# A change to a kernel

A Trainium2 kernel in raw Bass. Each change is traced through the code before it is run; then its result is given, and at the end why.

## The inputs

From the reference program:

~~~python
D_MODEL = 1024
BATCH = 1
SEQ = 256
DEPTH = 1
GLA_HEADS = 4
GLA_DK = D_MODEL // 2 // GLA_HEADS
GLA_DV = D_MODEL // GLA_HEADS
GLA_QK_W = GLA_HEADS * GLA_DK
GLA_V_W = GLA_HEADS * GLA_DV
GLA_GATE_RANK = 16
GLA_GATE_NORMALIZER = 16.0
GLA_LOG_GATE_MIN = -0.5
GLA_CHUNK = 64
SWA_HEADS = 8
SWA_KV_HEADS = 2
SWA_HEAD_DIM = 128
SWA_Q_W = SWA_HEADS * SWA_HEAD_DIM
SWA_KV_W = SWA_KV_HEADS * SWA_HEAD_DIM
SWA_WINDOW = 128
SWA_BLOCK = 128
ROPE_THETA = 10000.0
D_FF = -(-8 * D_MODEL // (3 * 256)) * 256
NORM_EPS = 1e-6
IN_SPLITS = (GLA_QK_W, GLA_QK_W, GLA_V_W, GLA_V_W, GLA_GATE_RANK, GLA_GATE_RANK,
             SWA_Q_W, SWA_KV_W, SWA_KV_W, D_MODEL, D_MODEL)
D_IN = sum(IN_SPLITS)
DEPTH_2 = 2
MLA_HEADS = 4
QK_NOPE = 128
QK_ROPE = 64
V_HEAD = 128
Q_RANK = 384
KV_RANK = 256
Q_BLOCK = 128
HG_HEADS = 4
HG_KEY = 128
HG_VAL = 128
HG_CHUNK = 64
MLA_WIDTH = MLA_HEADS * V_HEAD
HG_WIDTH = HG_HEADS * HG_VAL
HG_FDIM = HG_HEADS * HG_KEY
DENSE_FF = 2816
TOP_K = 2
def setup_inputs(seed=0):
    out = dict(first_inputs(seed))
    for name, value in second_inputs(seed + 1).items():
        if name != "x":
            out[name + "_2"] = value
    return out
def setup_inputs(seed=0):
    import zlib
    import numpy as np
    out = dict(_drawn_inputs(seed))
    spreads = {}
    factors = {'gla_gate_bias_fwd': 4.422,
     'gla_gate_bias_bwd': 2.817,
     'gla_out_norm_g': 3.125,
     'swa_q_norm_g': 3.329,
     'swa_k_norm_g': 4.454,
     'swa_sinks': 8.0,
     'q_a_norm_2': 5.192,
     'kv_a_norm_2': 4.609,
     'hg_lower_bounds_2': 8.0,
     'hg_out_norm_2': 4.821,
     'ffn_norm_2': 3.601}
    for name, (base, spread) in spreads.items():
        noise = np.random.default_rng([zlib.crc32(name.encode()), seed]).standard_normal(out[name].shape)
        drawn = base * np.exp(spread * noise) if base else spread * noise
        out[name] = __import__('jax').numpy.asarray(drawn.astype(out[name].dtype))
    for name, factor in factors.items():
        out[name] = (out[name] * factor).astype(out[name].dtype)
    return out
~~~

## The kernel

This version passes the check below. Parts that the changes do not touch are left out, as marked.

~~~python
from contextlib import ExitStack
import numpy as np
import concourse.bass as bass
from concourse import mybir
from concourse.bass import IndirectOffsetOnAxis
ALU = mybir.AluOpType
ACT = mybir.ActivationFunctionType
F32 = mybir.dt.float32
F32R = mybir.dt.float32r
I32 = mybir.dt.int32
U32 = mybir.dt.uint32
AX_X = mybir.AxisListType.X
P = 128
TOKENS = 256
T = TOKENS // P
D = 1024
# ... lines 17 to 19 left out
GLA_HEADS, GLA_DK, GLA_DV, GLA_RANK = 4, 128, 256, 16
SWA_HEADS, SWA_KV, HD, WINDOW = 8, 2, 128, 128
D_FF = 2816
Q_RANK, KV_RANK, ROPE = 384, 256, 64
MLA_HEADS, NOPE, V_HEAD = 4, 128, 128
HG_HEADS = 4
EXPERTS, EXPERT_FF = 8, 3584
LEVELS = [64, 32, 16, 8, 4, 2, 1]
LN_F_FLOOR = float(np.log(1e-30))
SLOT = 2048
SUB = 1024
BUFFERS = 4
SLOTS = 7
DENSE_SLOTS = 4
CAP = 128
MAX_ROUNDS = -(-TOKENS // CAP)
FF_STEP = 512
MOE_STEPS = EXPERT_FF // FF_STEP
MOE_LOADS = 3 * MOE_STEPS * 2
MOE_SUBS = 2 * MOE_LOADS
FF_UNIT = 256
# ... lines 41 to 47 left out
CONST_WORDS = 0
# ... lines 49 to 55 left out
    half = HD // 2
# ... lines 57 to 59 left out
    tiles = lambda a: a.reshape(T, P, -1).transpose(1, 0, 2).reshape(P, -1)
# ... lines 61 to 76 left out
    def told(name):
        counts[name] = counts.get(name, 0) + 1
        return counts[name]
# ... lines 80 to 82 left out
    def add(name, weight, start, width, k=KD):
# ... lines 84 to 138 left out
def build(nc, A, out):
# ... lines 140 to 165 left out
        down = A[f"{weight}_down"].rearrange("(k p) n -> p k n", p=P)
# ... lines 167 to 179 left out
    for j, (_, _, piece) in enumerate(subs):
# ... lines 181 to 187 left out
    USED0, HI0, LO0 = len(subs), made["w_hi_ready"], made["w_lo_by_vector"]
    load_freed = {}
    for j, (i, _, piece) in enumerate(subs):
        load_freed[i] = lo_count[j] if piece is not None else ("w_used", j + 1)
    with ExitStack() as ctx:
        sems = {}
        def sem(name):
            if name not in sems:
                sems[name] = ctx.enter_context(nc.semaphore(name))
            return sems[name]
# ... lines 198 to 206 left out
        const_sb = sb("const_sb", CONST_WORDS)
        level_masks = ctx.enter_context(nc.sbuf_tensor("level_masks", [P, (len(LEVELS) + 1) * P], I32))
        small = sb("small_sb", 304)
        more = sb("more_sb", 256 + 256)
        bank = [ctx.enter_context(nc.psum_tensor(f"bank{i}", [P, 512], F32)) for i in range(8)]
        gemm_bank, pair_bank = bank[0:4], bank[4:8]
        def work(at, words):
            assert at + words <= WORK
            at += DENSE_SLOTS * SLOT + SCRATCH
            return arena[:, at:at + words]
# ... lines 217 to 221 left out
        def piece_of(view, piece):
            axis, start, size = piece
# ... lines 224 to 226 left out
        def raw(j):
            i, _, piece = subs[j]
# ... lines 229 to 241 left out
        def tiles(ap, t=T):
            return ap.rearrange("p (t n) -> p t n", t=t)
        def over(ap, position, size):
            ap = ap.unsqueeze(position)
            shape = list(ap.shape)
            shape[position] = size
            return ap.to_broadcast(shape)
        le, ge, gt, lt, ident, ones = (const(c) for c in ("le", "ge", "gt", "lt", "ident", "ones"))
# ... lines 250 to 252 left out
        log_lb, log_rest = const_sb[:, lb_at:lb_at + 512], const_sb[:, lb_at + 512:lb_at + 1024]
        iota, inv_freq = const("iota"), const("inv_freq")
# ... lines 255 to 260 stand in the diff
        head_ms, head_rinv = tiny(20), tiny(20)
        row_max, sink_exp, row_sum, row_rec = tiny(16), tiny(16), tiny(16), tiny(16)
        sinks = tiny(SWA_HEADS)
        position = tiny(T).bitcast(I32)
# ... lines 265 to 317 left out
        mix, n_o = h, tiles(n_bT)
        n_c_junk = scratch(4096 + 512, 1024)
# ... lines 320 to 339 stand in the diff
        expert_parts = [("gate", 0), ("up", 0)]
        for s in range(1, MOE_STEPS):
            expert_parts += [("gate", s), ("up", s), ("down", s - 1)]
        expert_parts.append(("down", MOE_STEPS - 1))
# ... lines 344 to 364 left out
        def _(sp):
            for half in range(2):
                cols = slice(half * 512, (half + 1) * 512)
                sp.dma_start(x[:, :, cols], A["x"].rearrange("a (t p) d -> p (a t) d", p=P)[:, :, cols]) \
                    .then_inc(sem(f"x_landed{half}"), 16)
            for i, (src, k, width) in enumerate(loads):
                if i >= DENSE_SLOTS:
                    sp.wait_ge(sem(load_freed[i - DENSE_SLOTS][0]), load_freed[i - DENSE_SLOTS][1])
                sp.dma_start(slot(slot_of[i], k, width), src).then_inc(sem(f"landed{slot_of[i]}"), 16)
            def load(e, i):
                sp.dma_start(slot(i % SLOTS, *expert_shape(i)), expert_source(i, e)) \
                    .then_inc(sem(f"expert_landed{i % SLOTS}"), 16)
            def freed(it, i):
                sp.wait_ge(sem("w_lo_by_vector"), it * MOE_SUBS + (LO0 + 2 * i + 2))
# ... lines 379 to 403 stand in the diff
                    sp.wait_ge(sem(load_freed[last][0]), load_freed[last][1])
# ... lines 405 to 411 stand in the diff
                with sp.Fori(1, rounds) as r:
                    for i in range(SLOTS):
# ... lines 414 to 420 stand in the diff
                    .then_inc(sem("stored"), 16)
            sp.wait_ge(sem("stored"), 16 * T)
        @block.gpsimd
        def _(pool):
            def column(dst, vec):
                pool.dma_start(dst, vec.rearrange("(k p) -> p k", p=P)).then_inc(sem("small_landed"), 16)
            def rows(dst, src, name="small_landed"):
                pool.dma_start(dst, src).then_inc(sem(name), 16)
# ... lines 429 to 446 left out
            for j, (_, _, piece) in enumerate(subs):
                if piece is not None and lo_count[j][0] == "w_lo_by_gpsimd":
# ... lines 449 to 451 left out
                    pool.tensor_tensor(buffer(w_lo_sb, j, k, n), w, buffer(w_hi_sb, j, k, n).bitcast(F32),
                                       ALU.subtract).then_inc(sem("w_lo_by_gpsimd"), 1)
            pool.wait_ge(sem("expert_gain_landed"), 16)
# ... lines 455 to 474 stand in the diff
            def three_passes(out, still, moving, start, stop):
                pe.matmul(out, still[0], moving[0], start=start, stop=False)
                pe.matmul(out, still[0], moving[1], start=False, stop=False)
                return pe.matmul(out, still[1], moving[0], start=False, stop=stop)
            def gemm(name, left=None, between={}):
                first, end = span[name]
# ... lines 481 to 495 left out
                    mm.then_inc(sem("w_used"), 1)
# ... lines 497 to 499 left out
            def whole_gemm(name, left):
                i = subs[span[name][0]][0]
                _, k_tiles, width = loads[i]
# ... lines 503 to 510 left out
                mm.then_inc(sem("w_used"), 1)
# ... lines 512 to 516 left out
            def transpose_all(name, source, k_tiles, first=0, ready={}, banks=None):
                for i in banks or range(-(-k_tiles // 2)):
# ... lines 519 to 521 left out
                    for k in range(2 * i, min(2 * i + 2, k_tiles)):
                        for t in range(T):
                            at = (k % 2) * TOKENS + t * P
                            tr = pe.transpose(b[:, at:at + P], source(k, t), ident)
# ... lines 526 to 528 left out
            def transpose_heads(name, a):
                for t in range(T):
                    b = pair(name, t)
                    for i in range(4):
                        tr = pe.transpose(b[:, i * P:(i + 1) * P], a[:, t, i * P:(i + 1) * P], ident)
# ... lines 534 to 661 left out
                def down(u, last):
                    pe.wait_ge(sem(f"{tag}_hid"), u + 1)
                    hid = [tiles(a[u % 2]) for a in (hid_hi, hid_lo)]
                    first = span[f"{tag}_down{u}"][0]
                    for i in range(2):
                        pe.wait_ge(sem(lo_count[first + i][0]), lo_count[first + i][1])
                        w = [buffer(a, first + i, 1, D) for a in (w_hi_sb, w_lo_sb)]
                        for half in range(2):
                            for t in range(T):
                                mm = three_passes(sum_bank(tag, half, t)[:, :],
                                                  [a[:, i, t * P:(t + 1) * P] for a in hid],
                                                  [a[:, 0, half * 512:(half + 1) * 512] for a in w],
                                                  u == 0 and i == 0, last and i == 1)
                            if last and i == 1 and half == 0:
                                mm.then_inc(sem("half_done"), 1)
                        mm.then_inc(sem("w_used"), 1)
# ... lines 678 to 691 left out
                            mm.then_inc(sem("w_used"), 1)
# ... lines 693 to 830 left out
            for t in range(T):
                tr = pe.transpose(b[:, t * EXPERTS:(t + 1) * EXPERTS], e_logitT[:, t * P:(t + 1) * P],
# ... lines 833 to 842 left out
            y_bank, misc = pair_bank[0:2], pair_bank[2:4]
            def take_rows(number):
                pe.wait_ge(sem("e_rows_landed"), number * 16)
                for i in range(2):
                    for k in range(4 * i, 4 * i + 4):
                        tr = pe.transpose(gemm_bank[2 + i][:, (k % 4) * CAP:(k % 4 + 1) * CAP],
                                          e_rows[:, k * P:(k + 1) * P], ident[0:CAP, 0:CAP])
                    tr.then_inc(sem("e_gathered"), 1)
            def gather():
                pe.wait_ge(sem("e_placed"), T)
                for i in range(2):
                    for k in range(4 * i, 4 * i + 4):
                        for t in range(T):
# ... lines 856 to 862 stand in the diff
                def into_hidden(kind, s):
                    b = gemm_bank[2 * (s % 2) + (kind == "up")]
                    for i in range(4):
                        w = piece(part_end[kind, s] - 4 + i)
# ... lines 867 to 869 left out
                        mm.then_inc(sem("w_used"), 1)
                def turn(s):
                    pe.wait_ge(sem("e_hid_ready"), it * MOE_STEPS + s + 1)
                    for i in range(4):
# ... lines 874 to 885 stand in the diff
                            mm = three_passes(y_bank[half][0:CAP, :], [a[:, i, :] for a in hid],
                                              [a[:, 0, half * 512:(half + 1) * 512] for a in w],
                                              s == 0 and i == 0, last)
                            if last and half == 0:
                                mm.then_inc(sem("e_y0_done"), 1)
                        mm.then_inc(sem("w_used"), 1)
# ... lines 892 to 894 left out
                for s in range(MOE_STEPS - 1):
# ... lines 896 to 921 stand in the diff
            def link(instruction):
                instruction.then_inc(sem("scalar_step"), 1)
                act.wait_ge(sem("scalar_step"), told("scalar_step"))
            act.dma_start(ident, A["const_table"][:, 0:P]).then_inc(sem("first_landed"), 16)
# ... lines 926 to 928 left out
            def squares(quarters, ready, name):
                for q in quarters:
                    half, t = divmod(q, T)
                    act.wait_ge(sem(ready[q][0]), ready[q][1])
                    cols = slice(half * 512, (half + 1) * 512)
# ... lines 934 to 942 stand in the diff
                squares(range(T), quarters, f"ss_{tag}")
                act.activation(root, ones[:, 0:T], ACT.Sqrt)
                split_to(span[gemms[1]][1] + BUFFERS)
# ... lines 946 to 951 left out
            def expert_split(it, pieces):
                for j in pieces:
                    i = j // 2
                    if j % 2 == 0:
                        act.wait_ge(sem(f"expert_landed{i % SLOTS}"),
                                    it * (16 * MOE_LOADS // SLOTS) + 16 * (i // SLOTS + 1))
                    act.wait_ge(sem("w_used"), it * MOE_SUBS + (USED0 + j - BUFFERS + 1))
                    act.activation(expert_buffer(w_hi_sb, j), expert_piece(j % MOE_SUBS), ACT.Copy) \
                        .then_inc(sem("w_hi_ready"), 1)
            def gathered_hi(number):
                for i in range(2):
                    act.wait_ge(sem("e_gathered"), number * 2 + i + 1)
                    act.activation(e_hi[:, 4 * i:4 * i + 4, :], tiles(gemm_bank[2 + i][:, 0:4 * CAP], 4), ACT.Copy) \
                        .then_inc(sem("e_hi_ready"), 1)
# ... lines 966 to 973 left out
                            act.wait_ge(sem("w_used"), j - BUFFERS + 1)
                        act.activation(buffer(w_hi_sb, j, *w.shape[1:]), w, ACT.Copy).then_inc(sem("w_hi_ready"), 1)
                    split[0] = j + 1
            def evacuate(name, parts):
                split_to(span[name][1] + BUFFERS)
                act.wait_ge(sem("w_used"), span[name][1])
                for t in range(T):
                    j = gemm_at[name] + t
                    todo = parts(t)
                    for n, (dst, lo, hi, func, scale) in enumerate(todo):
                        ins = act.activation(dst, gemm_bank[j % 4][:, lo:hi], func, scale=scale)
# ... lines 985 to 1053 left out
            def ffn(tag):
                for u in range(FFN_UNITS):
                    gate_end = span[f"{tag}_gate{u}"][1]
                    split_to(gate_end + BUFFERS)
                    act.wait_ge(sem("f_scaled"), FFN_UNITS * (tag == "f2") + u + 1)
                    if u >= 2:
# ... lines 1060 to 1065 stand in the diff
                .then_inc(sem("bounds_landed"), 16)
# ... lines 1067 to 1079 stand in the diff
            act.activation(rope_cos[:, :, 0:32], rope_cos[:, :, 0:32], ACT.Sin).then_inc(sem("sines"), 1)
            act.wait_ge(sem("sines"), told("sines"))
            for l in range(2):
# ... lines 1083 to 1117 left out
                def level_exp(n):
                    half = LEVELS[n - 1]
                    E = n_E[n % 2].rearrange("p (n s c) -> p n s c", s=2, c=half)
                    X = n_X[n % 2].rearrange("p (n s c) -> p n s c", s=2, c=half)
# ... lines 1122 to 1169 left out
            act.activation(root, ones[:, 0:T], ACT.Exp)
            for t in range(T):
                act.activation(h[:, t, :], x[:, t, :], ACT.Identity, scale=rinv[:, t:t + 1]).then_inc(sem("e_scaled"), 1)
# ... lines 1173 to 1179 stand in the diff
                    finished(("gate", s))
                    act.activation(e_silu[s % 2], gemm_bank[2 * (s % 2)][0:CAP, :], ACT.Silu) \
                        .then_inc(sem("e_silu_ready"), 1)
                def hidden_hi(s):
                    act.wait_ge(sem("e_hid_turned"), it * MOE_STEPS + s + 1)
                    act.activation(hid_hi[s % 2], misc_bank[s % 2][:, 0:4 * CAP], ACT.Copy) \
                        .then_inc(sem("e_hid_hi"), 1)
                at = BUFFERS
                for s in range(MOE_STEPS):
# ... lines 1189 to 1240 stand in the diff
            def link(instruction):
                instruction.then_inc(sem("vector_step"), 1)
                dve.wait_ge(sem("vector_step"), told("vector_step"))
# ... lines 1244 to 1248 left out
            def copy_out(name, i, dst, rows=P, width=512):
                dve.tensor_copy(dst, bank_of(name, i)[0:rows, 0:width]).then_inc(sem("pair_read"), 1)
                dve.wait_ge(sem("pair_read"), told("pair_read"))
            def mul(dst, one, two, name="vector_step"):
                dve.tensor_tensor(dst, one, two, ALU.mult).then_inc(sem(name), 1)
                dve.wait_ge(sem(name), told(name))
            def mean(dst, src, count, name):
                dve.tensor_scalar(dst, src, 1.0 / count, EPS, ALU.mult, ALU.add).then_inc(sem(name), 1)
                dve.wait_ge(sem(name), told(name))
# ... lines 1258 to 1263 left out
            def split_out(name, gain=None, banks=range(KD // 2), pieces=0):
                for i in banks:
# ... lines 1266 to 1271 left out
                    else:
                        mul(hi, b, over(gain[:, k], 2, TOKENS))
                        for n in range(2):
                            ins = dve.scalar_tensor_tensor(lo[:, n, :], b[:, n, :], gain[:, 2 * i + n:2 * i + n + 1],
# ... lines 1276 to 1280 left out
            def expert_lo(it, pieces):
                for j in pieces:
                    dve.wait_ge(sem("w_hi_ready"), it * MOE_SUBS + (HI0 + j + 1))
                    dve.tensor_tensor(expert_buffer(w_lo_sb, j), expert_piece(j % MOE_SUBS),
                                      expert_buffer(w_hi_sb, j).bitcast(F32), ALU.subtract) \
                        .then_inc(sem("w_lo_by_vector"), 1)
# ... lines 1287 to 1296 left out
            def mean_square(tag):
                if f"ss_{tag}_halves" in by_halves:
                    dve.wait_ge(sem("gemm_read"), by_halves[f"ss_{tag}_halves"])
                    dve.wait_ge(sem(f"ss_{tag}"), T)
# ... lines 1301 to 1311 stand in the diff
                split_out(f"hT_{tag}", gain_T[tag])
                mean_square(tag)
# ... lines 1314 to 1322 left out
            dve.tensor_scalar(rinv_q, rinv, GLA_DK ** -0.5, None, ALU.mult).then_inc(sem("rinv_q_ready"), 1)
# ... lines 1324 to 1451 left out
                dve.wait_ge(sem("w_used"), span[gemms[1]][1])
# ... lines 1453 to 1463 left out
                    dve.wait_ge(sem("w_used"), gate_end)
                    mul(tiles(f_gate[u % 2]), tiles(gemm_bank[2 * (u % 2)][:, :]), row, "f_scaled")
                    lo_to(min(up_end + BUFFERS, ffn_range[tag][1]))
                    dve.wait_ge(sem("w_used"), up_end)
# ... lines 1468 to 1478 left out
                        dve.wait_ge(sem("w_used"), ffn_range[tag][1])
# ... lines 1480 to 1511 left out
            for l in range(2):
# ... lines 1513 to 1651 left out
                for t in range(T):
# ... lines 1653 to 1655 left out
                    part = row_max[:, t * MLA_HEADS:(t + 1) * MLA_HEADS]
# ... lines 1657 to 1680 left out
            for t in range(T):
                ins = dve.tensor_scalar(e_logit[:, t, :], b[:, t * EXPERTS:(t + 1) * EXPERTS], rinv[:, t:t + 1], None,
# ... lines 1683 to 1694 left out
            dve.tensor_tensor(e_mask, e_oh0, e_oh1, ALU.add).then_inc(sem("e_mask_ready"), 1)
# ... lines 1696 to 1703 left out
            link(dve.scalar_tensor_tensor(e_base, over(iota[:, 0:EXPERTS], 1, T), float(MAX_ROUNDS * CAP),
                                          tiles(b[:, 0:16]), ALU.mult, ALU.add))
            dve.scalar_tensor_tensor(e_pos, e_mask, -far, tiles(b[:, 0:16]), ALU.mult, ALU.add) \
                .then_inc(sem("pair_read"), 1)
# ... lines 1708 to 1719 stand in the diff
                    link(dve.tensor_scalar(e_cntx[:, 1:2], e_cnt, float(n * CAP), None, ALU.is_gt))
# ... lines 1721 to 1738 stand in the diff
                    dve.tensor_tensor(e_hid[s % 2], e_silu[s % 2], gemm_bank[2 * (s % 2) + 1][0:CAP, :], ALU.mult) \
                        .then_inc(sem("e_hid_ready"), 1)
                def hidden_lo(s):
                    dve.wait_ge(sem("e_hid_hi"), it * MOE_STEPS + s + 1)
                    dve.tensor_tensor(hid_lo[s % 2], pair_bank[2 + s % 2][:, 0:4 * CAP], hid_hi[s % 2].bitcast(F32),
                                      ALU.subtract).then_inc(sem("e_hid_split"), 1)
                at = BUFFERS
                for s in range(MOE_STEPS):
                    if s >= 1:
                        until = part_end["gate", s] + BUFFERS + 1
                        expert_lo(it, range(at, until))
                        hidden_lo(s - 1)
                        at = until
                    until = part_end["up", s] + BUFFERS
# ... lines 1753 to 1789 stand in the diff
                dve.scalar_tensor_tensor(x[:, t, :], x[:, t, :], rinv[:, t:t + 1], fin_gain, ALU.mult, ALU.mult) \
                    .then_inc(sem("result"), 1)
_OUTS = [((1, TOKENS, D), "float32")]
def kernel(**inputs):
# ... lines 1794 to 1798 left out
    for name, value in {**inputs, "const_table": table, "level_masks": masks}.items():
        a = np.ascontiguousarray(value)
        arrays[f"in_{name}"] = a
        A[name] = nc.dram_tensor(f"in_{name}", a.shape, mybir.dt.from_np(a.dtype), kind="ExternalInput").ap()
# ... lines 1803 to 1807 left out
    for part in ("gate", "up", "down"):
# ... lines 1809 to 1816 left out
~~~

## The check

Each version is built for the chip and then run in the instruction-level simulator with its race detector on. The run must end, and the outputs must be finite and agree with the reference within bounds. A version can fail by a data race, a semaphore race, a deadlock, NaN or inf, wrong values, a read of memory that it has not written, or a refusal by the build. The simulator fills memory that was never written with NaN and refuses most reads of bytes that still belong to an earlier tile.

## Change 1, to the kernel above

~~~diff
--- before.py
+++ after.py
@@ -255,6 +255,7 @@
         x, h = tiles(x_sb[:, :]), tiles(h_sb[:, :])
         left_hi, left_lo = tiles(left_hi_sb[:, :], KD), tiles(left_lo_sb[:, :], KD)
         norms = ("f0", "f1", "l0", "g0", "l1", "g1")
+        norm_number = {tag: n + 1 for n, tag in enumerate((*norms, "last"))}
         gain_T = {n: tiny(KD) for n in norms}
         c_gain = [tiny(5) for _ in range(2)]
         ss, ms, root, rinv, rinv_q = tiny(2 * T), tiny(T), tiny(T), tiny(T), tiny(T)
@@ -320,20 +321,23 @@
         e_logit, e_top, e_prob, e_mask, e_pos, e_oh0, e_oh1, e_idf = (tiles(work(16 * i, 16)) for i in range(8))
         e_idx = tiles(work(128, 16)).bitcast(U32)
         e_d, e_gate, e_cnt, e_cntx = work(144, 2), tiles(work(146, 4)), work(150, 1), work(151, 2)
-        e_rowf, e_row = tiles(work(160, 4)), work(164, 4).bitcast(I32)
+        e_rowf, e_row, e_backf, e_back_row = (tiles(work(160 + 4 * i, 4)) for i in range(4))
+        e_row, e_back_row = e_row[:, :, :].bitcast(I32), e_back_row[:, :, :].bitcast(I32)
+        e_share, e_rank, e_first = tiles(work(176, 4)), tiles(work(180, 4)), tiles(work(184, 4))
         e_rounds = work(153, 1).bitcast(I32)
         e_logitT = work(6144, TOKENS)[0:EXPERTS, :]
-        e_P = tiles(work(256, T * CAP))
-        e_base, e_pick = tiles(work(512, 16)), tiles(work(528, 16))
+        e_P, e_G = tiles(work(256, T * CAP)), tiles(work(512, T * CAP))
+        e_GT = work(768, 256)[0:CAP, :]
+        e_base, e_pick, e_number = tiles(work(192, 16)), tiles(work(208, 16)), tiles(work(224, 4))
         e_hi, e_lo = left_hi[:, :, 0:CAP], left_lo[:, :, 0:CAP]
         e_silu, e_hid = ([work(1024 * n + 512 * i, 512)[0:CAP, :] for i in range(2)] for n in (1, 2))
         e_y = work(3072, 1024)[0:CAP, :]
         e_rows = work(10240, D)[0:CAP, :]
         e_back = [h, tiles(work(8192, T * D))]
         sent = nc.dram_tensor("sent", (EXPERTS, MAX_ROUNDS, CAP, D), F32, kind="Internal").ap()
-        returned = nc.dram_tensor("returned", (EXPERTS, MAX_ROUNDS, CAP, D), F32, kind="Internal").ap()
-        sent_rows, returned_rows = (a.rearrange("e r c d -> (e r c) d") for a in (sent, returned))
-        SENT = 16 * 4
+        returned = nc.dram_tensor("returned", (EXPERTS, CAP, D), F32, kind="Internal").ap()
+        sent_rows, returned_rows = sent.rearrange("e r c d -> (e r c) d"), returned.rearrange("e c d -> (e c) d")
+        LAST = EXPERTS - 1
         fin_gain, e_gain = work(4096, 1024), work(7168, 1024)
         block = ctx.enter_context(nc.Block())
         dma = ctx.enter_context(nc.allow_non_contiguous_dma("vectors laid over partitions, small"))
@@ -379,25 +383,38 @@
             def take_rows(it, e, r):
                 sp.wait_ge(sem("e_gathered"), it * 2)
                 sp.dma_start(e_rows, sent[e, r, :, :]).then_inc(sem("e_rows_landed"), 16)
-            def own(it, e, r, more):
+            def give_rows(e):
+                sp.wait_ge(sem("e_y_read"), e * 2 + 2)
+                sp.dma_start(returned[e, :, :], e_y).then_inc(sem("rows_returned"), 16)
+            def own(it, e, r, more, give=None):
                 freed(it, 1)
                 load(e, SLOTS)
                 load(e, SLOTS + 1)
                 for i in range(SLOTS + 2, MOE_LOADS):
                     freed(it, i - SLOTS)
                     load(e, i)
+                    if give is not None and i == MOE_LOADS // 3:
+                        give()
                     if more and i == MOE_LOADS // 2:
                         sp.wait_ge(sem("e_sent"), 16 * 2 * T)
                         take_rows(it + 1, e + 1, r)
-            def one_round(r):
-                first = r * EXPERTS
-                with sp.Fori(0, EXPERTS - 1) as e:
-                    it = first + e
+            def next_first(it, e):
+                for i in range(SLOTS):
+                    freed(it, i + MOE_LOADS - SLOTS)
+                    load(e + 1, i)
+            def first_round():
+                own(0, 0, 0, True)
+                next_first(0, 0)
+                with sp.Fori(1, LAST) as e:
+                    own(e, e, 0, True, lambda: give_rows(e))
+                    next_first(e, e)
+                own(LAST, LAST, 0, False, lambda: give_rows(LAST))
+            def later_round(r):
+                with sp.Fori(0, LAST) as e:
+                    it = r * EXPERTS + e
                     own(it, e, r, True)
-                    for i in range(SLOTS):
-                        freed(it, i + MOE_LOADS - SLOTS)
-                        load(e + 1, i)
-                own(first + EXPERTS - 1, EXPERTS - 1, r, False)
+                    next_first(it, e)
+                own(r * EXPERTS + LAST, LAST, r, False)
             for i in range(SLOTS):
                 if i < DENSE_SLOTS:
                     last = max(n for n in range(len(loads)) if slot_of[n] == i)
@@ -405,7 +422,7 @@
                 else:
                     sp.wait_ge(sem("pair_read"), pair_end["mixT_1"])
                 load(0, i)
-            one_round(0)
+            first_round()
             sp.wait_ge(sem("rounds_known"), 1)
             rounds = sp.value_load(e_rounds[0:1, 0:1], min_val=1, max_val=MAX_ROUNDS)
             with sp.If(rounds > 1):
@@ -414,7 +431,7 @@
                         freed(r * EXPERTS - 1, i + MOE_LOADS - SLOTS)
                         load(0, i)
                     take_rows(r * EXPERTS, 0, r)
-                    one_round(r)
+                    later_round(r)
             for t in range(T):
                 sp.wait_ge(sem("result"), t + 1)
                 sp.dma_start(out.rearrange("a (t p) d -> p (a t) d", p=P)[:, t, :], x[:, t, :]) \
@@ -455,20 +472,21 @@
             for t in range(T):
                 pool.wait_ge(sem("e_scaled"), t + 1)
                 pool.tensor_tensor(h[:, t, :], h[:, t, :], e_gain, ALU.mult).then_inc(sem("e_tokens_ready"), 1)
-            pool.wait_ge(sem("rows_stored"), SENT)
+            pool.wait_ge(sem("rows_filled"), 16 * EXPERTS * MAX_ROUNDS)
             pool.wait_ge(sem("e_tokens_ready"), T)
             pool.wait_ge(sem("e_row_ready"), 1)
             for n in range(2):
                 for t in range(T):
-                    pool.indirect_dma_start(sent_rows, IndirectOffsetOnAxis(ap=e_row[:, 2 * n + t:2 * n + t + 1], axis=0),
+                    pool.indirect_dma_start(sent_rows, IndirectOffsetOnAxis(ap=e_row[:, n, t:t + 1], axis=0),
                                             h[:, t, :], None).then_inc(sem("e_sent"), 16)
             pool.wait_ge(sem("e_sent"), 16 * 2 * T)
             pool.wait_ge(sem("e_gathered"), 2)
-            pool.wait_ge(sem("all_stored"), 1)
+            pool.wait_ge(sem("e_back_row_ready"), 1)
+            pool.wait_ge(sem("rows_returned"), 16 * LAST)
             for t in range(T):
                 for n in range(2):
                     pool.indirect_dma_start(e_back[n][:, t, :], None, returned_rows,
-                                            IndirectOffsetOnAxis(ap=e_row[:, 2 * n + t:2 * n + t + 1], axis=0)) \
+                                            IndirectOffsetOnAxis(ap=e_back_row[:, n, t:t + 1], axis=0)) \
                         .then_inc(sem(f"e_returned{n}_{t}"), 16)
         @block.tensor
         def _(pe):
@@ -856,7 +874,7 @@
                             mm = pe.matmul(gemm_bank[2 + i][:, (k % 4) * CAP:(k % 4 + 1) * CAP],
                                            h[:, t, k * P:(k + 1) * P], e_P[:, t, :], start=(t == 0), stop=(t == T - 1))
                     mm.then_inc(sem("e_gathered"), 1)
-            def expert(it, more):
+            def expert(it, more, scatter, later=False):
                 def piece(j):
                     pe.wait_ge(sem("w_lo_by_vector"), it * MOE_SUBS + (LO0 + j + 1))
                     return [expert_buffer(a, j) for a in (w_hi_sb, w_lo_sb)]
@@ -874,12 +892,14 @@
                         tr = pe.transpose(misc[s % 2][:, i * CAP:(i + 1) * CAP], e_hid[s % 2][:, i * P:(i + 1) * P],
                                           ident[0:CAP, 0:CAP])
                     tr.then_inc(sem("e_hid_turned"), 1)
-                def down(s):
+                def down(s, chunks=range(4)):
                     pe.wait_ge(sem("e_hid_split"), it * MOE_STEPS + s + 1)
-                    if s == 0:
+                    if s == 0 and later:
+                        pe.wait_ge(sem("e_added"), it * 4 + 4)
+                    elif s == 0:
                         pe.wait_ge(sem("e_y_read"), it * 2 + 2)
                     hid = [tiles(a[s % 2], 4) for a in (hid_hi, hid_lo)]
-                    for i in range(4):
+                    for i in chunks:
                         w = piece(part_end["down", s] - 4 + i)
                         last = s == MOE_STEPS - 1 and i == 3
                         for half in range(2):
@@ -896,26 +916,47 @@
                     into_hidden("gate", s + 1)
                     turn(s)
                     into_hidden("up", s + 1)
-                    down(s)
+                    if s < MOE_STEPS - 2:
+                        down(s)
+                down(MOE_STEPS - 2, range(0, 2))
                 turn(MOE_STEPS - 1)
+                down(MOE_STEPS - 2, range(2, 3))
                 if more:
                     take_rows(it + 1)
+                down(MOE_STEPS - 2, range(3, 4))
+                if scatter:
+                    pe.wait_ge(sem("e_weighted"), (it - LAST) * T + T)
+                    for t in range(T):
+                        tr = pe.transpose(misc[1][0:CAP, t * P:(t + 1) * P], e_G[:, t, :], ident)
+                    tr.then_inc(sem("e_turned"), 1)
                 down(MOE_STEPS - 1)
+                if scatter:
+                    pe.wait_ge(sem("e_GT_ready"), it - LAST + 1)
+                    pe.wait_ge(sem("e_y0_ready"), it - LAST + 1)
+                    for t in range(T):
+                        for half in range(2):
+                            if t == 0 and half == 1:
+                                pe.wait_ge(sem("e_y1_ready"), it - LAST + 1)
+                            pe.matmul((misc, y_bank)[half][t][:, :], e_GT[:, t * P:(t + 1) * P],
+                                      e_y[:, half * 512:(half + 1) * 512], start=True, stop=True) \
+                                .then_inc(sem("e_scattered"), 1)
             pe.wait_ge(sem("e_tokens_ready"), T)
-            def one_round(r, again):
-                if again:
-                    take_rows(r * EXPERTS)
-                else:
-                    gather()
-                with pe.Fori(0, EXPERTS - 1) as e:
-                    expert(r * EXPERTS + e, True)
-                expert(r * EXPERTS + (EXPERTS - 1), False)
-            one_round(0, False)
+            def first_round():
+                gather()
+                with pe.Fori(0, LAST) as e:
+                    expert(e, True, False)
+                expert(LAST, False, True)
+            def later_round(r):
+                take_rows(r * EXPERTS)
+                with pe.Fori(0, LAST) as e:
+                    expert(r * EXPERTS + e, True, True, True)
+                expert(r * EXPERTS + LAST, False, True, True)
+            first_round()
             pe.wait_ge(sem("rounds_known"), 1)
             rounds = pe.value_load(e_rounds[0:1, 0:1], min_val=1, max_val=MAX_ROUNDS)
             with pe.If(rounds > 1):
                 with pe.Fori(1, rounds) as r:
-                    one_round(r, True)
+                    later_round(r)
         @block.scalar
         def _(act):
             told = counter()
@@ -934,9 +975,9 @@
                     act.activation(h[:, t, cols], x[:, t, cols], ACT.Square, accum_out=ss[:, q:q + 1]) \
                         .then_inc(sem(name), 1)
             def factor(tag):
-                act.wait_ge(sem(f"ms_{tag}"), 1)
-                act.activation(root, ms, ACT.Sqrt).then_inc(sem(f"root_{tag}"), 1)
-                act.wait_ge(sem(f"rinv_{tag}"), 1)
+                act.wait_ge(sem("ms_ready"), norm_number[tag])
+                act.activation(root, ms, ACT.Sqrt).then_inc(sem("root_ready"), 1)
+                act.wait_ge(sem("rinv_ready"), norm_number[tag])
             def mixed(gemms, product, ready, tag):
                 evacuate(gemms[0], into(product, 0))
                 quarters = [(ready, q + 1) for q in range(2 * T)]
@@ -1060,6 +1101,8 @@
                         act.wait_ge(sem(f"{tag}_hid"), u - 1)
                     act.activation(f_silu[u % 2], f_gate[u % 2], ACT.Silu) \
                         .then_inc(sem(f"{tag}_silu"), 1)
+                    if 1 <= u <= EXPERTS:
+                        fill_rows(EXPERTS * (tag == "f2") + u - 1)
                 split_to(ffn_range[tag][1] + BUFFERS)
             act.wait_ge(sem("pair_read"), pair_end["so"])
             act.dma_start(log_lb, A["hg_lower_bounds_2"][0:1, :].to_broadcast([P, 512])) \
@@ -1067,13 +1110,10 @@
             act.dma_start(log_rest, A["hg_lower_bounds_2"][1:2, :].to_broadcast([P, 512])) \
                 .then_inc(sem("bounds_landed"), 16)
             act.wait_ge(sem("small_landed"), SMALL_LANDED)
-            fill = over(const_sb[:, P:P + D // 2], 1, EXPERTS * MAX_ROUNDS)
-            for half in range(2):
-                cols = slice(half * (D // 2), (half + 1) * (D // 2))
-                act.dma_start(sent[:, :, :, cols].rearrange("e r c d -> c (e r) d"), fill) \
-                    .then_inc(sem("rows_stored"), 16)
-                act.dma_start(returned[:, 1:, :, cols].rearrange("e r c d -> c (e r) d"), fill[:, EXPERTS:, :]) \
-                    .then_inc(sem("rows_stored"), 16)
+            fill = over(const_sb[:, P:P + D // 2], 1, 2)
+            def fill_rows(number):
+                act.dma_start(sent[number // MAX_ROUNDS, number % MAX_ROUNDS, :, :].rearrange("c (a d) -> c a d", a=2), fill) \
+                    .then_inc(sem("rows_filled"), 16)
             ffn("f1")
             act.wait_ge(sem("angle_ready"), 2)
             link(act.activation(rope_sin[:, :, 32:64], rope_sin[:, :, 32:64], ACT.Sin))
@@ -1173,7 +1213,7 @@
             act.wait_ge(sem("e_gap"), 1)
             act.activation(e_gate[:, 1, :], e_d, ACT.Exp).then_inc(sem("e_odds"), 1)
             act.wait_ge(sem("e_odds"), told("e_odds"))
-            def expert(it, e, r, more):
+            def expert(it, more, scatter, give=None):
                 def finished(part):
                     act.wait_ge(sem("w_used"), it * MOE_SUBS + (USED0 + part_end[part]))
                 def silu(s):
@@ -1189,52 +1229,63 @@
                     until = part_end["gate", s] + BUFFERS
                     expert_split(it, range(at, until))
                     silu(s)
+                    if s == 0 and give is not None:
+                        give()
                     if s >= 1:
                         expert_split(it, range(until, until + 1))
                         until += 1
                         hidden_hi(s - 1)
                     at = until
-                expert_split(it, range(at, MOE_SUBS - 2))
+                expert_split(it, range(at, MOE_SUBS - 3))
                 hidden_hi(MOE_STEPS - 1)
-                expert_split(it, range(MOE_SUBS - 2, MOE_SUBS))
+                expert_split(it, range(MOE_SUBS - 3, MOE_SUBS - 2))
                 if more:
                     gathered_hi(it + 1)
+                expert_split(it, range(MOE_SUBS - 2, MOE_SUBS))
+                if scatter:
+                    act.wait_ge(sem("e_turned"), it - LAST + 1)
+                    act.activation(e_GT, pair_bank[3][0:CAP, 0:TOKENS], ACT.Copy).then_inc(sem("e_GT_ready"), 1)
                 if more:
-                    expert_split(it, range(MOE_SUBS, MOE_SUBS + BUFFERS - 1))
-                act.wait_ge(sem("rows_stored"), it * 32 + SENT)
+                    expert_split(it, range(MOE_SUBS, MOE_SUBS + BUFFERS))
+                if scatter:
+                    act.wait_ge(sem("e_y0_done"), it + 1)
+                    act.activation(e_y[:, 0:512], pair_bank[0][0:CAP, :], ACT.Copy).then_inc(sem("e_y0_ready"), 1)
+                    finished(("down", MOE_STEPS - 1))
+                    act.activation(e_y[:, 512:1024], pair_bank[1][0:CAP, :], ACT.Copy).then_inc(sem("e_y1_ready"), 1)
+            def copy_y(it, stored):
+                if stored is not None:
+                    act.wait_ge(sem("rows_returned"), stored)
+                act.wait_ge(sem("w_used"), it * MOE_SUBS + (USED0 + MOE_SUBS))
                 for half in range(2):
-                    if half == 0:
-                        act.wait_ge(sem("e_y0_done"), it + 1)
-                    else:
-                        finished(("down", MOE_STEPS - 1))
-                        if more:
-                            expert_split(it, range(MOE_SUBS + BUFFERS - 1, MOE_SUBS + BUFFERS))
-                    cols = slice(half * 512, (half + 1) * 512)
-                    act.activation(e_y[:, cols], pair_bank[half][0:CAP, :], ACT.Copy).then_inc(sem("e_y_read"), 1)
-                    act.wait_ge(sem("e_y_read"), it * 2 + (2 + half + 1))
-                    act.dma_start(returned[e, r, :, cols], e_y[:, cols]).then_inc(sem("rows_stored"), 16)
-            def one_round(r, again):
-                if again:
-                    expert_split(r * EXPERTS, range(BUFFERS))
+                    act.activation(e_y[:, half * 512:(half + 1) * 512], pair_bank[half][0:CAP, :], ACT.Copy) \
+                        .then_inc(sem("e_y_read"), 1)
+            def first_round():
+                gathered_hi(0)
+                expert(0, True, False)
+                expert(1, True, False, lambda: copy_y(0, None))
+                with act.Fori(2, LAST) as e:
+                    expert(e, True, False, lambda: copy_y(e - 1, e * 16 - 16))
+                expert(LAST, False, True, lambda: copy_y(LAST - 1, LAST * 16 - 16))
+            def later_round(r):
+                expert_split(r * EXPERTS, range(BUFFERS))
                 gathered_hi(r * EXPERTS)
-                with act.Fori(0, EXPERTS - 1) as e:
-                    expert(r * EXPERTS + e, e, r, True)
-                expert(r * EXPERTS + (EXPERTS - 1), EXPERTS - 1, r, False)
-            one_round(0, False)
+                with act.Fori(0, LAST) as e:
+                    expert(r * EXPERTS + e, True, True)
+                expert(r * EXPERTS + LAST, False, True)
+            first_round()
             act.wait_ge(sem("rounds_known"), 1)
             rounds = act.value_load(e_rounds[0:1, 0:1], min_val=1, max_val=MAX_ROUNDS)
             with act.If(rounds > 1):
                 with act.Fori(1, rounds) as r:
-                    one_round(r, True)
-            act.wait_ge(sem("rows_stored"), rounds * (2 * 16 * EXPERTS) + SENT)
-            act.activation(root, ones[:, 0:T], ACT.Sqrt).then_inc(sem("all_stored"), 1)
+                    later_round(r)
+            act.activation(root, ones[:, 0:T], ACT.Sqrt)
             for t in range(T):
-                act.wait_ge(sem("x_final"), t + 1)
+                act.wait_ge(sem("e_added"), rounds * (4 * EXPERTS) + (4 - 2 * T + 2 * (t + 1)))
                 act.activation(h[:, t, :], x[:, t, :], ACT.Square, accum_out=ss[:, t:t + 1]) \
                     .then_inc(sem("ss_last"), 1)
                 act.wait_ge(sem("ss_last"), told("ss_last"))
-            act.wait_ge(sem("ms_last"), 1)
-            act.activation(root, ms, ACT.Sqrt).then_inc(sem("root_last"), 1)
+            act.wait_ge(sem("ms_ready"), norm_number["last"])
+            act.activation(root, ms, ACT.Sqrt).then_inc(sem("root_ready"), 1)
         @block.vector
         def _(dve):
             told = counter()
@@ -1301,11 +1352,11 @@
                 else:
                     dve.wait_ge(sem(f"ss_{tag}"), 2 * T)
                 link(dve.tensor_tensor(ms, ss[:, 0:T], ss[:, T:2 * T], ALU.add))
-                mean(ms, ms, D, f"ms_{tag}")
+                mean(ms, ms, D, "ms_ready")
             def factor(tag):
-                dve.wait_ge(sem(f"root_{tag}"), 1)
-                dve.reciprocal(rinv, root).then_inc(sem(f"rinv_{tag}"), 1)
-                dve.wait_ge(sem(f"rinv_{tag}"), told(f"rinv_{tag}"))
+                dve.wait_ge(sem("root_ready"), norm_number[tag])
+                dve.reciprocal(rinv, root).then_inc(sem("rinv_ready"), 1)
+                dve.wait_ge(sem("rinv_ready"), norm_number[tag])
             by_halves = {"ss_f1_halves": gemm_at["wo1"] + T, "ss_g0_halves": gemm_at["wo1_0"] + T,
                          "ss_g1_halves": gemm_at["wo1_1"] + T}
             def norm(tag):
@@ -1708,12 +1759,30 @@
             dve.wait_ge(sem("pair_read"), told("pair_read"))
             dve.tensor_scalar(e_pos, e_pos, far, None, ALU.add).then_inc(sem("e_y_read"), 2)
             dve.wait_ge(sem("e_y_read"), 2)
+            def pick(dst, src):
+                for n, one_hot in enumerate((e_oh0, e_oh1)):
+                    mul(e_pick, src, one_hot)
+                    link(dve.tensor_reduce(dst[:, n, :], e_pick, AX_X, ALU.add))
             def rows_of():
-                for n, one_hot in enumerate((e_oh0, e_oh1)):
-                    mul(e_pick, e_base, one_hot)
-                    link(dve.tensor_reduce(e_rowf[:, n, :], e_pick, AX_X, ALU.add))
-                dve.tensor_copy(e_row, e_rowf[:, :, :].rearrange("p n t -> p (n t)")).then_inc(sem("e_row_ready"), 1)
+                pick(e_rowf, e_base)
+                dve.tensor_copy(e_row, e_rowf).then_inc(sem("e_row_ready"), 1)
                 dve.wait_ge(sem("e_row_ready"), 1)
+            def back_rows():
+                numbers = over(iota[:, 0:EXPERTS], 1, T)
+                pick(e_number, numbers)
+                link(dve.scalar_tensor_tensor(e_rank, e_number, -float(MAX_ROUNDS * CAP), e_rowf, ALU.mult, ALU.add))
+                link(dve.tensor_scalar(e_first, e_rank, float(CAP), None, ALU.is_lt))
+                link(dve.tensor_scalar(e_share, e_number, float(LAST), None, ALU.is_lt))
+                mul(e_first, e_first, e_share)
+                link(dve.scalar_tensor_tensor(e_backf, e_number, float(CAP), e_rank, ALU.mult, ALU.add))
+                mul(e_backf, e_backf, e_first)
+                mul(e_share, e_gate, e_first)
+                dve.tensor_copy(e_back_row, e_backf).then_inc(sem("e_back_row_ready"), 1)
+                dve.wait_ge(sem("e_back_row_ready"), 1)
+                for t in range(T):
+                    link(dve.tensor_scalar(e_prob[:, t, :], e_oh0[:, t, :], e_gate[:, 0, t:t + 1], None, ALU.mult))
+                    link(dve.scalar_tensor_tensor(e_prob[:, t, :], e_oh1[:, t, :], e_gate[:, 1, t:t + 1], e_prob[:, t, :],
+                                                  ALU.mult, ALU.add))
             def count_rounds():
                 link(dve.tensor_scalar(e_cntx[:, 0:1], e_cnt, float(CAP), 1.0, ALU.is_gt, ALU.add))
                 for n in range(2, MAX_ROUNDS):
@@ -1721,18 +1790,23 @@
                     link(dve.tensor_tensor(e_cntx[:, 0:1], e_cntx[:, 0:1], e_cntx[:, 1:2], ALU.add))
                 dve.tensor_copy(e_rounds, e_cntx[:, 0:1]).then_inc(sem("rounds_known"), 1)
                 dve.wait_ge(sem("rounds_known"), told("rounds_known"))
-            def place():
-                for t in range(T):
-                    dve.tensor_scalar(e_P[:, t, :], iota, e_pos[:, t, 0:1], None, ALU.is_equal) \
+            def place(e, number):
+                for t in range(T):
+                    dve.tensor_scalar(e_P[:, t, :], iota, e_pos[:, t, bass.ds(e, 1)], None, ALU.is_equal) \
                         .then_inc(sem("e_placed"), 1)
-                    dve.wait_ge(sem("e_placed"), t + 1)
+                    dve.wait_ge(sem("e_placed"), T * number + t + 1)
+            def weigh(e, number):
+                for t in range(T):
+                    dve.tensor_scalar(e_G[:, t, :], e_P[:, t, :], e_prob[:, t, bass.ds(e, 1)], None, ALU.mult) \
+                        .then_inc(sem("e_weighted"), 1)
+                    dve.wait_ge(sem("e_weighted"), T * number + t + 1)
             def gathered_lo(number):
                 for i in range(2):
                     dve.wait_ge(sem("e_hi_ready"), number * 2 + i + 1)
                     k = slice(4 * i, 4 * i + 4)
                     dve.tensor_tensor(e_lo[:, k, :], tiles(gemm_bank[2 + i][:, 0:4 * CAP], 4),
                                       e_hi[:, k, :].bitcast(F32), ALU.subtract).then_inc(sem("e_x_ready"), 1)
-            def expert(it, more):
+            def expert(it, e, more, scatter, fetch=None):
                 def multiply(s):
                     dve.wait_ge(sem("e_silu_ready"), it * MOE_STEPS + s + 1)
                     dve.wait_ge(sem("w_used"), it * MOE_SUBS + (USED0 + part_end["up", s]))
@@ -1753,37 +1827,63 @@
                     expert_lo(it, range(at, until))
                     multiply(s)
                     at = until
-                expert_lo(it, range(at, MOE_SUBS - 2))
+                    if s == 2 and scatter:
+                        place(e, it - LAST + 1)
+                    if s == 4 and scatter:
+                        weigh(e, it - LAST)
+                expert_lo(it, range(at, MOE_SUBS - 3))
                 hidden_lo(MOE_STEPS - 1)
+                expert_lo(it, range(MOE_SUBS - 3, MOE_SUBS - 2))
+                if more:
+                    gathered_lo(it + 1)
                 expert_lo(it, range(MOE_SUBS - 2, MOE_SUBS))
                 if more:
-                    gathered_lo(it + 1)
                     expert_lo(it, range(MOE_SUBS, MOE_SUBS + BUFFERS))
-            def one_round(r, first=False):
-                if first:
-                    place()
-                    rows_of()
-                    count_rounds()
+                if fetch is not None:
+                    fetch()
+                if scatter:
+                    for t in range(T):
+                        for half in range(2):
+                            dve.wait_ge(sem("e_scattered"), 4 * (it - LAST) + (2 * t + half + 1))
+                            part = x[:, t, half * 512:(half + 1) * 512]
+                            b = pair_bank[(2, 0)[half] + t]
+                            dve.tensor_tensor(part, part, b[:, :], ALU.add).then_inc(sem("e_added"), 1)
+                    dve.wait_ge(sem("e_added"), 4 * it + 8)
+            def fetch_rows():
+                for t in range(T):
+                    for n in range(2):
+                        dve.wait_ge(sem(f"e_returned{n}_{t}"), 16)
+                        ins = dve.scalar_tensor_tensor(x[:, t, :], e_back[n][:, t, :], e_share[:, n, t:t + 1], x[:, t, :],
+                                                       ALU.mult, ALU.add)
+                        if n == 0:
+                            link(ins)
+                    ins.then_inc(sem("e_added"), (4 * LAST + 4) // T)
+                dve.wait_ge(sem("e_added"), 4 * LAST + 4)
+            def first_round():
+                place(0, 0)
+                rows_of()
+                count_rounds()
+                expert_lo(0, range(BUFFERS))
+                gathered_lo(0)
+                back_rows()
+                with dve.Fori(0, LAST) as e:
+                    expert(e, e, True, False)
+                expert(LAST, LAST, False, True, fetch_rows)
+            def later_round(r):
                 expert_lo(r * EXPERTS, range(BUFFERS))
                 gathered_lo(r * EXPERTS)
-                with dve.Fori(0, EXPERTS - 1) as e:
-                    expert(r * EXPERTS + e, True)
-                expert(r * EXPERTS + (EXPERTS - 1), False)
-            one_round(0, True)
+                with dve.Fori(0, LAST) as e:
+                    expert(r * EXPERTS + e, e, True, True)
+                expert(r * EXPERTS + LAST, LAST, False, True)
+            first_round()
             rounds = dve.value_load(e_rounds[0:1, 0:1], min_val=1, max_val=MAX_ROUNDS)
             with dve.If(rounds > 1):
                 with dve.Fori(1, rounds) as r:
-                    one_round(r)
-            for t in range(T):
-                for n in range(2):
-                    dve.wait_ge(sem(f"e_returned{n}_{t}"), 16)
-                    ins = dve.scalar_tensor_tensor(x[:, t, :], e_back[n][:, t, :], e_gate[:, n, t:t + 1], x[:, t, :],
-                                                   ALU.mult, ALU.add)
-                    if n == 0:
-                        link(ins)
-                ins.then_inc(sem("x_final"), 1)
+                    dve.tensor_scalar(e_pos, e_pos, float(CAP), None, ALU.subtract).then_inc(sem("e_shifted"), 1)
+                    dve.wait_ge(sem("e_shifted"), r)
+                    later_round(r)
             dve.wait_ge(sem("ss_last"), T)
-            mean(ms, ss[:, 0:T], D, "ms_last")
+            mean(ms, ss[:, 0:T], D, "ms_ready")
             factor("last")
             dve.wait_ge(sem("final_gain_landed"), 16)
             for t in range(T):
~~~

### Trace

1. Hunks in diff order.
- Setup: `norm_number` counts seven norms. The small work tiles at 160 to 227 are rearranged, `e_G` takes 512..767 and `e_GT` takes 768..1023. `returned` becomes `(EXPERTS, CAP, D)` with no round axis. `LAST = 7`.
- SP: adds `give_rows`, an optional `give` in `own`, and `next_first`, `first_round`, `later_round`.
- Pool: waits `rows_filled`, scatters by `e_row[:, n, t]`, waits `rows_returned`, and gathers by `e_back_row`.
- PE: `down` takes chunks. The last expert and all later rounds transpose `e_G` and scatter into `misc` and `y_bank`.
- Scalar: shared norm semaphores, `fill_rows` inside `ffn`, delayed `copy_y`, and a scatter path.
- Vector: `pick`, `back_rows`, `place`, `weigh`, `fetch_rows`, and `e_added`.

2. Norm semaphores. `ms_ready`, `root_ready` and `rinv_ready` each rise once per norm, and the waits use `norm_number[tag]` 1..7. Each norm needs the previous one's round trip between scalar and vector, so the counts do not run ahead. Whether every norm calls `factor` in the order of the tuple sits in omitted lines.

3. Small tiles. `e_rowf`, `e_row`, `e_backf`, `e_back_row` occupy 160..175. `e_share`, `e_rank`, `e_first` occupy 176..187, `e_base` 192..207, `e_pick` 208..223, `e_number` 224..227, `e_P` 256..511, `e_G` 512..767, `e_GT` 768..1023, and `e_silu` starts at 1024. No two overlap.

4. Fill of `sent`. `if 1 <= u <= EXPERTS` gives eight calls in f1 and eight in f2 if `FFN_UNITS` is 2816/256 = 11. The numbers are 0..15, which covers 8 experts by 2 rounds. The pool waits `16 * EXPERTS * MAX_ROUNDS` = 256, which is 16 DMAs by 16. The `fill` source has shape [128, 2, 512], matching the destination's split. `fill_rows` is defined before `ffn("f1")` runs. `sent` is fully covered before the token scatter.

5. Does the `e_y_read` chain run? The vector engine starts it at 2 with the `e_pos` instruction, and `copy_y` adds 2 per expert. PE before `down(0)` waits `it * 2 + 2`. At it=0 that is 2. At it=1 it is 4, supplied by `copy_y(0, None)` after `silu(0)` of expert 1. At it=7 it is 16, supplied by `copy_y(6, 96)`. `silu(0)` needs only gate 0, which PE issues before that wait, so there is no cycle.

6. Does `rows_returned` support the waits? SP gives once in each of experts 1..7. Scalar at e=2 waits `e * 16 - 16` = 16, at e=4 it waits 48, and at e=7 it waits 96 after six gives. The pool waits `16 * LAST` = 112 after seven gives. These counts are reachable.

7. Which data does each give carry? During scalar expert 1, `copy_y(0, None)` waits for all 84 sub-pieces of expert 0 and copies y_bank to `e_y`, so `e_y` then holds expert 0. `e_y_read` is 4.
SP calls `own(e, e, 0, True, lambda: give_rows(e))` with e=1. Inside, `sp.wait_ge(sem("e_y_read"), e * 2 + 2)` is 4, which matches expert 0's copy. The next line is `sp.dma_start(returned[e, :, :], e_y)`, so expert 0's rows land in `returned[1]`.
Middle trip, e=4: the wait is 10, i.e. after `copy_y(3)`, and the destination is `returned[4]`. Last, `give_rows(LAST)`: the wait is 16, `e_y` holds expert 6, and the destination is `returned[7]`. The rows written are therefore `returned[1..7]`, and `returned[0]` is never written.

8. Does the reader shift by one as well? `e_rank = e_rowf - 256 * e_number`. `e_backf = CAP * e_number + e_rank`, then it is multiplied by `e_first`, with no added CAP. `e_row` addresses `sent` as expert * 256 + rank, while SP reads `sent[e, r]`, so numbers run from 0. The test `is_lt` against LAST agrees with 0..7.
A token for expert 0 with rank 5 reads row 5, inside `returned[0]`. A token for expert 3 reads `returned[3]`, which holds expert 2. A masked choice (expert 7, or rank at least 128) has `e_first` = 0 and so reads row 0, again in `returned[0]`. No shift compensates.

9. Is `returned[0]` written elsewhere? The removed scalar block held the fill of `returned[:, 1:, ...]` and the per-expert stores `returned[e, r, :, cols]`. The new scalar code writes only `sent`, and the only remaining store into `returned` is `give_rows`. The bytes of expert 0 therefore keep the NaN fill when the pool's gather reads them. A zero `e_share` does not rescue this: `fetch_rows` multiplies the NaN by zero and adds the NaN to `x`. With 512 choices over 8 experts, some must hit expert 0 or be masked unless both sets are empty. An empty expert 7 and expert 0 with no overflow anywhere is not plausible, and wrong expert rows would remain even then.

10. Can scalar overwrite `e_y` in expert 7 while `give_rows(7)` still reads it? No wait for 112 precedes that activation. Scalar does wait full `expert_landed` counts of loads issued after the give on the same SP queue. The Trainium skill's DMA page says that within one queue of one engine, a later descriptor completing means the earlier one has finished reading. The 128-partition shapes give k = 16 for both. The read is done, and 112 covers the write for the pool.

11. Scatter counts. `fetch_rows` adds 16 per tile, 32 in all, then four scattered adds reach 36 = 4*7+8. Scalar's final waits at rounds=1 are 34 and 36. PE in a later round at it=8 waits 36. Before PE writes `misc[1]` it waits `e_GT_ready`, and before `y_bank[0]` it waits `e_y1_ready`, after scalar has read both banks. `place(7, 1)` waits `e_placed` 3 and 4. All meet.

12. Weighing. No hang, space fault or engine-rule fault shows in the printed lines. The certain fault is the row index in `give_rows`: expert e-1's result is stored under e, leaving `returned[0]` unwritten. The first symptom should be the pool's indirect gather reading never-written DRAM. The NaN it carries into `x` is the consequence, and swapped expert rows come behind it. Forecast: failure as a read of unwritten memory, with a NaN report as the nearest alternative.

Verdict before the run: it reads memory that it has not written, or goes out of bounds (chance of passing: 3 in 100).

### Result

The version produced NaN or inf.

~~~text
NonfiniteError: returned has 30720 nan elements, 23.4375% of the runs that the gather moves
~~~

## Trying a fix

Steps 7 and 9 of the trace found this: `returned[0]` is never written. The message's 30720 NaN elements are 30 rows of D = 1024, and 23.4375% is 30 of the 128 rows that one indirect gather moves. The store needs index `e - 1`, since its wait already matches that expert.

~~~diff
--- before.py
+++ after.py
@@ -386,5 +386,5 @@
             def give_rows(e):
                 sp.wait_ge(sem("e_y_read"), e * 2 + 2)
-                sp.dma_start(returned[e, :, :], e_y).then_inc(sem("rows_returned"), 16)
+                sp.dma_start(returned[e - 1, :, :], e_y).then_inc(sem("rows_returned"), 16)
             def own(it, e, r, more, give=None):
                 freed(it, 1)
~~~

The seven stores now fill `returned[0]` to `returned[6]`, the experts that `back_rows` addresses. Masked choices read row 0, which is written and finite, and their share of zero removes it. No count, wait or DMA shape changes. The runtime index `e - 1` runs from 0 to 5 inside the loop and is 6 at the last call. The remaining risk is a hidden fault, such as the reuse of `e_y` in the last expert or a value error that the NaN covered; neither looks likely. Chance of passing: 90 in 100.

The patched version passed the check.

The run confirms that the shifted index ends the NaN in the simulator; the patched version was not run on a chip. The patch cures the fault: each of the seven stores takes the block of the expert held in `e_y`. It adds no order and gives up nothing of the change. Adding `CAP` to `e_backf` would instead need the masked row moved to a written block. The pass does not show whether a later round ran.

## Why change 1 failed

The writer and the reader of `returned` must use one index for a row, and every row that the gather can address, the masked one included, needs a writer. The rule comes from the code's own row formula. Before the change, the scalar engine copied and stored a result in the same trip, under that trip's own `e`, and `returned[:, 1:, ...]` had a fill, so no delay stood between buffer and index.

A chip would be harmed too: expert 0's tokens would take leftover DRAM, and tokens of experts 1 to 6 would take the preceding expert's rows (not run).

The trace in hindsight. The forecast had the right cause; steps 7, 8 and 9 decided it and hold. Step 12 put "a read of unwritten memory" first and a NaN report next; the check reported the same bytes as NaN in the gather's source. Step 4 took `FFN_UNITS` as 11 on an "if", and step 2 left the order of norms open. Step 10's k = 16 "for both" leans on `expert_source`, which is left out. The patched version supports the reachability of the first round's counts in steps 5, 6 and 11, in the simulator only; whether a later round ran, and with it the wait at it=8, is not printed.

To carry over. When a store is delayed to a later loop trip, work out which trip's data the buffer holds at that moment, and check the destination index against the reader's row formula at the first and last trips. Include the row that masked choices fall back to, since a zero weight does not remove a NaN.
